# A change to a kernel

A Trainium2 kernel in Tile. Each change is traced through the code before it is run; then its result is given, and at the end why.

## The inputs

From the reference program:

~~~python
D_MODEL = 1024
BATCH = 1
SEQ = 1024
DEPTH = 1
SB_HEADS = 8
SB_HEAD_DIM = 64
MLA_HEADS = 8
QK_NOPE_DIM = 64
QK_ROPE_DIM = 32
V_HEAD_DIM = 64
Q_LORA_RANK = 256
KV_LORA_RANK = 128
SB_WIDTH = SB_HEADS * SB_HEAD_DIM
MLA_WIDTH = MLA_HEADS * V_HEAD_DIM
D_MIX = SB_WIDTH + MLA_WIDTH
IN_COLS = 3 * SB_WIDTH + Q_LORA_RANK + KV_LORA_RANK + QK_ROPE_DIM
D_FF = 2816
CONV_WIDTH = 3
PLE_DIM = 256
Q_BLOCK = 128
ROPE_THETA = 10000.0
NORM_EPS = 1e-6
MAX_POS_OFFSET = 4096
kernel_name = 'hybrid_stickbreak_mla_block'
_drawn_inputs = setup_inputs
def setup_inputs(seed: int = 0) -> dict:
    key = jax.random.key(seed)
    ks = jax.random.split(key, 24)
    f32 = jnp.float32
    def normal(k, shape, scale):
        return jax.random.normal(k, shape, f32) * scale
    def gain(k, shape):
        return 1.0 + 0.05 * jax.random.normal(k, shape, f32)
    L = DEPTH
    x = normal(ks[0], (BATCH, SEQ, D_MODEL), 1.0)
    p = normal(ks[1], (DEPTH, BATCH, SEQ, PLE_DIM), 1.0)
    offsets = jax.random.randint(ks[2], (BATCH, 1), 0, MAX_POS_OFFSET, dtype=jnp.int32)
    positions = offsets + jnp.arange(SEQ, dtype=jnp.int32)[None, :]
    return {
        'x': x,
        'p': p,
        'positions': positions,
        'w_in': normal(ks[3], (L, D_MODEL, IN_COLS), D_MODEL ** -0.5),
        'g_pre_mix': gain(ks[4], (L, D_MODEL)),
        'g_q_lat': gain(ks[5], (L, Q_LORA_RANK)),
        'w_q_up': normal(ks[6], (L, Q_LORA_RANK, MLA_HEADS * (QK_NOPE_DIM + QK_ROPE_DIM)), Q_LORA_RANK ** -0.5),
        'g_kv_lat': gain(ks[7], (L, KV_LORA_RANK)),
        'w_kv_up': normal(ks[8], (L, KV_LORA_RANK, MLA_HEADS * (QK_NOPE_DIM + V_HEAD_DIM)), KV_LORA_RANK ** -0.5),
        'g_grp_sb': gain(ks[9], (L, SB_WIDTH)),
        'g_grp_mla': gain(ks[10], (L, MLA_WIDTH)),
        'w_o': normal(ks[11], (L, D_MIX, D_MODEL), D_MIX ** -0.5),
        'g_post_mix': gain(ks[12], (L, D_MODEL)),
        'g_pre_ffn': gain(ks[13], (L, D_MODEL)),
        'w_up': normal(ks[14], (L, D_MODEL, 2 * D_FF), D_MODEL ** -0.5),
        'conv_w': normal(ks[15], (L, CONV_WIDTH, 2 * D_FF), CONV_WIDTH ** -0.5),
        'conv_b': normal(ks[16], (L, 2 * D_FF), 0.01),
        'w_down': normal(ks[17], (L, D_FF, D_MODEL), D_FF ** -0.5),
        'g_post_ffn': gain(ks[18], (L, D_MODEL)),
        'w_ple': normal(ks[19], (L, PLE_DIM, D_MODEL), PLE_DIM ** -0.5),
        'g_ple_gate': gain(ks[20], (L, D_MODEL)),
        'w_ple_gate': normal(ks[21], (L, D_MODEL, D_MODEL), D_MODEL ** -0.5),
        'b_ple_gate': normal(ks[22], (L, D_MODEL), 0.01),
        'g_post_ple': gain(ks[23], (L, D_MODEL)),
    }
def setup_inputs(seed=0):
    import zlib
    import numpy as np
    out = dict(_drawn_inputs(seed))
    spreads = {}
    factors = {'conv_b': 7.687, 'g_ple_gate': 6.068, 'b_ple_gate': 64.0}
    for name, (base, spread) in spreads.items():
        noise = np.random.default_rng([zlib.crc32(name.encode()), seed]).standard_normal(out[name].shape)
        drawn = base * np.exp(spread * noise) if base else spread * noise
        out[name] = __import__('jax').numpy.asarray(drawn.astype(out[name].dtype))
    for name, factor in factors.items():
        out[name] = (out[name] * factor).astype(out[name].dtype)
    return out
~~~

## The kernel

This version passes the check below. Parts that the changes do not touch are left out, as marked.

~~~python
import math
from contextlib import ExitStack
import concourse.bass as bass
import concourse.tile as tile
from concourse import mybir
from concourse.masks import make_identity
from concourse._compat import with_exitstack
F32 = mybir.dt.float32
F32R = mybir.dt.float32r
I32 = mybir.dt.int32
AF = mybir.ActivationFunctionType
ALU = mybir.AluOpType
AX = mybir.AxisListType
BF16 = mybir.dt.bfloat16
PSUM = bass.MemoryType.PSUM
P = 128
S = 1024
D = 1024
NT = 8
NK = 8
H = 512
HD = 64
DFF = 2816
NCH = DFF // P
EPS = 1e-6
NEG = -1.0e30
QL = 256
KVL = 128
ROPE = 32
LAT = QL + KVL + ROPE
# ... lines 31 to 38 stand in the diff
NORM_GROUPS = (((0, 1), (2, 3)), ((0, 1, 2, 3),))
NORM_ACT = ((1, 3), ())
@with_exitstack
def tile_hybrid_block(ctx: ExitStack, tc: tile.TileContext, a: dict, out: bass.AP):
    nc = tc.nc
    act, dve, pool, pe, sp = nc.scalar, nc.vector, nc.gpsimd, nc.tensor, nc.sync
    const = ctx.enter_context(tc.tile_pool(name="const", bufs=1))
    stage = ctx.enter_context(tc.tile_pool(name="stage", bufs=1))
    dram = ctx.enter_context(tc.tile_pool(name="dram", bufs=1, space=bass.MemoryType.DRAM))
    o_dram = dram.tile([8, P, S], F32, name="o_dram")
    x1_dram = dram.tile([NT, P, D], F32, name="x1_dram")
    e_dram = dram.tile([NT, P, D], F32, name="e_dram")
    lat_dram = dram.tile([P, NT, LAT], F32, name="lat_dram")
    q_dram = dram.tile([4, P, NT, 2 * QW], F32, name="q_dram")
# ... lines 53 to 58 stand in the diff
    ones_r = const.tile([P, 2], F32R, name="ones_r")
    mask_sb = const.tile([P, P], F32R, name="mask_sb")
    mask_ml = const.tile([P, P], F32R, name="mask_ml")
    one_f = const.tile([P, 2], F32, name="one_f")
    dve.memset(one_f, 1.0)
    dve.tensor_copy(ident_r, ident)
    dve.tensor_copy(ones_r, one_f)
    def load_const(name, shape, dt=F32):
        t = const.tile(shape, dt, name="c_" + name)
        pool.dma_start(t, a[name])
        return t
    uid = [0]
    def nm(s):
        uid[0] += 1
        return f"{s}_{uid[0]}"
    def split(h, l, src, gain=None, on_pool=False):
        if gain is None:
            act.copy(h, src)
            (pool if on_pool else dve).tensor_tensor(l, src, h, ALU.subtract)
        else:
            act.activation(h, src, AF.Copy, scale=gain)
            dve.scalar_tensor_tensor(l, src, gain, h, ALU.mult, ALU.subtract)
    def load_w(src, width=512):
        w = stage.tile([P, 512], F32, tag="ws", name=nm("ws"), bufs=3)
        dst = w[:, :width]
        if len(src.shape) == 3:
            dst = dst.rearrange("p (a b) -> p a b", a=src.shape[1])
        sp.dma_start(dst, src)
        return w
    def split_w(src, width=512, gain=None, on_pool=False, where=None):
        w = load_w(src, width)
        wh = (where or stage).tile([P, 512], F32R, tag="wh", name=nm("wh"), bufs=4)
        wl = (where or stage).tile([P, 512], F32R, tag="wl", name=nm("wl"), bufs=4)
        split(wh[:, :width], wl[:, :width], w[:, :width], gain, on_pool)
        return wh, wl
    def mm3(ps, lh, ll, rh, rl, start, stop):
        pe.matmul(ps, lh, rh, start=start, stop=False)
        pe.matmul(ps, lh, rl, start=False, stop=False)
        pe.matmul(ps, ll, rh, start=False, stop=stop)
    def rstd_dve(small, ssq, count, n, tag, bufs=None):
# ... lines 99 to 101 left out
        dve.tensor_scalar(m, ssq, 1.0 / count, EPS, ALU.mult, ALU.add)
        dve.tensor_scalar(y, m.bitcast(I32), -0.5, float(0x5F3759DF), ALU.mult, ALU.add)
        y = y.bitcast(F32)
        for _ in range(3):
# ... lines 106 to 123 left out
    class Fill:
# ... lines 125 to 128 left out
        def add(self, g, later=0):
            self.gens.append((g, later))
        def one(self):
            g, later = self.gens[0]
            tc.cur_priority += later
            try:
                r = next(g)
                self.free = r is not None
                if r == "wait":
# ... lines 138 to 142 left out
        def step(self, amount=1.0):
            self.credit = self.credit + amount if self.gens else 0.0
            while self.credit >= 1.0 and self.gens:
                self.credit -= 1.0
                self.one()
# ... lines 148 to 151 left out
        def drain(self):
            while self.gens:
                self.one()
            self.credit = 0.0
    fill = Fill()
    prepare = Fill()
    now = {}
    def bank():
        return now["bank"]()
    def tmp(dt=F32):
        return now["tmp"](dt)
    big_a = ctx.enter_context(tc.tile_pool(name="big_a", bufs=2, reuse_waits="tile"))
    sb_scope = ExitStack()
    scope_b = ExitStack()
    big_b = scope_b.enter_context(tc.tile_pool(name="big_b", bufs=2, reuse_waits="tile"))
    ata = sb_scope.enter_context(tc.tile_pool(name="attn_a", bufs=1, side="right",
                                              reuse_waits="tile"))
    hTh = [p_.tile([P, 4, S], F32R, tag="b", name=nm("hTh")) for p_ in (big_a, big_b)]
    hTl = [p_.tile([P, 4, S], F32R, tag="b", name=nm("hTl")) for p_ in (big_a, big_b)]
    def sb_tiles(c):
        ks = [ata.tile([P, S], F32R, tag=tag, name=nm(tag), bufs=2) for tag in ("ka", "kb")]
# ... lines 173 to 176 left out
    def project(ci, consume, ths=(0, 1), ws=None):
        ws = ws or [split_w(w_in_block(ci, k4)) for k4 in range(2)]
        for th in ths:
            ps = bank()
            for k in range(NK):
                wh, wl = ws[k // 4]
# ... lines 183 to 191 left out
    def to_q(tiles):
        def consume(th, ps):
# ... lines 194 to 198 left out
            for e in range(2):
                q, z = tiles["q"][e], tiles["qz"][e][th]
                split(z[hs[e], :], q[hs[e], sl], ps[hs[e], :])
                act.copy(q[hs[1 - e], sl], ps[hs[e], :])
        return consume
    def to_k(tiles):
        def consume(th, ps):
            sl = slice(th * H, th * H + H)
            for e in range(2):
                k = tiles["k"][e]
                split(k[hs[e], sl], k[hs[1 - e], sl], ps[hs[e], :])
        return consume
    def to_v(tiles):
        def consume(th, ps):
            vr = ata.tile([P, H], F32, tag="vt", name=nm("vt"), bufs=2)
            act.copy(vr, ps)
            p2 = bank()
# ... lines 216 to 218 left out
            js = slice(th * 4, th * 4 + 4)
            for e in range(2):
                vt = tiles["v"][e]
                split(vt[:, js, 0:HD], vt[:, js, HD:2 * HD], pv[:, :, e, :])
        return consume
    pairs = [sb_tiles(0)]
    with tc.tile_pool(name="pre", bufs=1) as pre, \
            tc.tile_pool(name="prep", bufs=8, space=PSUM, reuse_waits="tile") as prep:
        def pbank(tag, bufs):
            return prep.tile([P, H], F32, tag=tag, name=nm("pm"), bufs=bufs)
        now["bank"] = lambda: pbank("mm", 5)
        xs = []
        def load_x(ts):
            for t in ts:
                xt = pre.tile([P, D], F32, tag="xt", name=nm("xt"), bufs=6)
                sp.dma_start(xt, a["x"][t * P:(t + 1) * P, :])
                xs.append(xt)
        load_x(range(4))
        first = [load_w(w_in_block(4, 0)), load_w(w_in_block(4, 1)), load_w(w_in_block(8, 0))]
        load_x(range(4, 6))
        g_pre_mix = load_const("g_pre_mix", [P, NK])
        posi = pre.tile([P, NT], I32, name="posi")
        pool.dma_start(posi, a["positions"])
        invf = pre.tile([P, 16], F32, name="invf")
        pool.dma_start(invf, a["inv_freq"].to_broadcast([P, 16]))
        g_lat = load_const("g_lat", [P, 3])
        g_grp = load_const("g_grp", [P, NK])
# ... lines 246 to 252 stand in the diff
            pool.affine_select(out=mf, in_=mf, compare_op=op_, fill=NEG, base=0,
                               pattern=[[-1, P]], channel_multiplier=1)
            dve.tensor_copy(dst, mf)
        def normed(th):
            for ts in NORM_GROUPS[th]:
                n = len(ts)
                ssq = pre.tile([P, n], F32, tag=f"ssq{n}", name=nm("ssq"), bufs=2)
                for i, t in enumerate(ts):
                    junk = pre.tile([P, D], BF16, tag="junk", name=nm("junk"), bufs=1)
                    act.activation(junk, xs[th * 4 + t], AF.Square, accum_out=ssq[:, i:i + 1])
                r = rstd_dve(pre, ssq, D, n, f"rx{n}", 2)
                for i, t in enumerate(ts):
                    x_ = xs[th * 4 + t]
                    if t in NORM_ACT[th]:
                        act.activation(x_, x_, AF.Copy, scale=r[:, i:i + 1])
                    else:
                        dve.tensor_scalar(x_, x_, r[:, i:i + 1], None, ALU.mult)
            for k in range(NK):
# ... lines 271 to 274 left out
                sl = slice(th * H, th * H + H)
                split(hTh[k // 4][:, k % 4, sl], hTl[k // 4][:, k % 4, sl], ps,
                      g_pre_mix[:, k:k + 1])
        def split_of(w):
            wh = stage.tile([P, 512], F32R, tag="wh", name=nm("wh"), bufs=4)
            wl = stage.tile([P, 512], F32R, tag="wl", name=nm("wl"), bufs=4)
            split(wh, wl, w, None, True)
            return wh, wl
# ... lines 283 to 286 left out
        rest = 2 * math.pi
        for bits in (9, 9, 9):
            e = math.floor(math.log2(rest))
            q = 2.0 ** (e - bits + 1)
            c = math.floor(rest / q) * q
            parts.append(c)
            rest -= c
        parts.append(rest)
        def rotary():
# ... lines 296 to 298 left out
            for dst, off in ((sin_t, 0.0), (cos_t, 0.25)):
                kk = pre.tile([P, NT, 16], F32, tag="kk", name=nm("kk"), bufs=1)
# ... lines 301 to 304 left out
                src = ang
                for c in parts:
# ... lines 307 to 309 left out
                    src = rr
# ... lines 311 to 349 left out
        for _ in project(4, to_k(pairs[0]), (0,), kws):
            pass
        for _ in project(8, to_v(pairs[0]), (0,), vws):
# ... lines 353 to 361 left out
        for _ in project(4, to_k(pairs[0]), (1,), kws):
            pass
        for _ in project(8, to_v(pairs[0]), (1,), vws):
            pass
    atb = sb_scope.enter_context(tc.tile_pool(name="attn_b", bufs=1, side="right",
                                              reuse_waits="tile"))
# ... lines 368 to 373 left out
    def weighted_sum(u, p_, ptr, pav, rate):
        g, w, v = u["g"], u["w"], u["v"]
        av = pav.tile([P, H], F32, tag="av", name=nm("av"))
        last = 4 * g + 3
# ... lines 378 to 387 left out
            th = p_.tile([P, H], F32R, tag="th", name=nm("th"), bufs=2)
# ... lines 389 to 413 left out
        for _ in start(units[0]):
# ... lines 415 to 428 left out
    def psum(name, bufs, side="left"):
        cm = tc.tile_pool(name=name, bufs=bufs, space=PSUM, side=side, reuse_waits="tile")
        return cm, cm.__enter__()
    def one_bank(pool_, tag):
        return pool_.tile([P, H], F32, tag=tag, name=nm(tag))
    def cycle(makers):
        n = [0]
        def make():
            n[0] += 1
            return makers[(n[0] - 1) % len(makers)]()
        return make
    ptr = ctx.enter_context(tc.tile_pool(name="ptr", bufs=2, space=PSUM, reuse_waits="tile"))
    pav = ctx.enter_context(tc.tile_pool(name="pav", bufs=1, space=PSUM, reuse_waits="tile"))
    ppj = ctx.enter_context(tc.tile_pool(name="ppj", bufs=1, space=PSUM, reuse_waits="tile"))
    x_cm, px = psum("px", 2)
    y_cm, py = psum("py", 2, "right")
    now["bank"] = cycle([lambda: one_bank(ppj, "pj")] + [lambda: one_bank(px, "pj")] * 2)
    now["tmp"] = lambda dt: atb.tile([P, H], dt, tag="lt", name=nm("lt"), bufs=4)
    def latent_t(j, th, lh, ll):
        src = tmp().rearrange("p (t c) -> p t c", t=4)
        sp.dma_start(src, lat_dram[:, th * 4:th * 4 + 4, j * P:(j + 1) * P])
        ps = bank()
# ... lines 451 to 453 left out
    def mla_prepare(kv_only):
        if kv_only:
# ... lines 456 to 468 left out
            for th in range(2):
# ... lines 470 to 477 left out
                for c in range(4):
# ... lines 479 to 481 left out
                    ks = tmp()
# ... lines 483 to 494 left out
        for th in range(2):
# ... lines 496 to 500 left out
        for th in range(2):
# ... lines 502 to 525 left out
        for _ in z:
# ... lines 527 to 535 left out
        z = u["tiles"]
# ... lines 537 to 558 left out
    def sb_pre(u):
        c, g, e = u["c"], u["g"], u["e"]
        if e == 0 and g == 0:
            fill.drain()
# ... lines 563 to 570 left out
        u["tiles"] = pairs[c]
# ... lines 572 to 582 left out
    fill.drain()
    scope_b.close()
    x_cm.__exit__(None, None, None)
    mq_cm = tc.tile_pool(name="mla_q", bufs=1, reuse_waits="tile")
    mq = mq_cm.__enter__()
    x_cm, px = psum("px2", 1)
    now["bank"] = lambda: one_bank(ppj, "pj")
    sb_scope.close()
    shared = tc.tile_pool(name="shared", bufs=1, side="right", reuse_waits="tile")
    sh = shared.__enter__()
    def gain_row(name):
        t = sh.tile([P, D], F32, tag="gb", name=nm(name), bufs=2)
        sp.dma_start(t, a[name].to_broadcast([P, D]))
        return t
    def halves(p_):
        return [p_.tile([P, NK, H], F32R, tag="b", name=nm("bh")) for _ in range(2)]
    def group_ssq(src, sq, s, ps):
        act.activation(sq, src, AF.Square)
        dve.tensor_reduce(s[0], sq.rearrange("p c t -> p t c"), AX.X, ALU.add)
        split(s[1], s[2], s[0])
        pe.matmul(ps[:, :2], s[1], ones_r, start=True, stop=False)
        pe.matmul(ps[:, :2], s[2], ones_r, start=False, stop=True)
    def o_tile(c0, t):
        src = tmp().rearrange("p (c t) -> p c t", c=4)
        sp.dma_start(src, o_dram[c0:c0 + 4, :, t * P:(t + 1) * P].rearrange("c p t -> p c t"))
        return src
    def group_rstd(c0, ts):
        n = len(ts)
        ssm = sh.tile([P, n], F32, tag=f"ssm{n}", name=nm("ssm"))
        for j, t in enumerate(ts):
            src = o_tile(c0, t)
            sq = tmp().rearrange("p (c t) -> p c t", c=4)
            s_ = [sh.tile([P, P], dt, tag=f"s{i}", name=nm("s"))
                  for i, dt in enumerate((F32, F32R, F32R))]
            ps = bank()
            group_ssq(src, sq, s_, ps)
            dve.tensor_copy(ssm[:, j:j + 1], ps[:, 0:1])
            yield True
        return rstd_dve(sh, ssm, 512, n, f"rg{n}")
    def group_product(c0, ts, consume):
        for dh in range(2):
            ds_ = slice(dh * 512, dh * 512 + 512)
            wo = [split_w(a["w_o"][(c0 + c) * P:(c0 + c + 1) * P, ds_], 512,
                          g_grp[:, c0 + c:c0 + c + 1], where=now.get("wo")) for c in range(4)]
            yield True
            for j, t in enumerate(ts):
                src = o_tile(c0, t)
                oh = tmp(F32R).rearrange("p (c t) -> p c t", c=4)
                ol = tmp(F32R).rearrange("p (c t) -> p c t", c=4)
                act.copy(oh, src)
                pool.tensor_tensor(ol, src, oh, ALU.subtract)
                yield True
                ps = bank()
                for c in range(4):
                    pe.matmul(ps, oh[:, c], wo[c][0], start=c == 0, stop=False)
                    pe.matmul(ps, oh[:, c], wo[c][1], start=False, stop=False)
                yield
                for c in range(4):
# ... lines 641 to 651 stand in the diff
        rm = yield from group_rstd(4, ts)
        def consume(j, t, ds_, dh, ps):
            r = rows[j][:, ds_]
            dve.scalar_tensor_tensor(r, ps, rm[:, j:j + 1], r, ALU.mult, ALU.add)
        yield from group_product(4, ts, consume)
        hd_ = (slice(0, H), slice(H, D))
        def rstd_rows():
            ssq = sh.tile([P, 4], F32, tag="ssq", name=nm("ssq"), bufs=2)
            for j in range(4):
                junk = tmp().bitcast(BF16)
                act.activation(junk, rows[j], AF.Square, accum_out=ssq[:, j:j + 1])
            return rstd_dve(sh, ssq, D, 4, "rn", 2)
        r = rstd_rows()
        for j, t in enumerate(ts):
            dve.scalar_tensor_tensor(rows[j], rows[j], r[:, j:j + 1], g_post_mix, ALU.mult,
                                     ALU.mult)
            for h_ in hd_:
                xt = tmp()
                sp.dma_start(xt, a["x"][t * P:(t + 1) * P, h_])
                pool.tensor_tensor(rows[j][:, h_], rows[j][:, h_], xt, ALU.add)
            pool.dma_start(x1_dram[t], rows[j])
            yield "chain"
        r = rstd_rows()
        for j in range(4):
            for k4, h_ in enumerate(hd_):
                n = tmp()
                dve.scalar_tensor_tensor(n, rows[j][:, h_], r[:, j:j + 1], g_pre_ffn[:, h_],
                                         ALU.mult, ALU.mult)
# ... lines 680 to 688 stand in the diff
        pt = []
        for i in range(2):
            t0 = th * H + i * 256
            pt.append(tmp().rearrange("p (t d) -> p t d", t=2))
            sp.dma_start(pt[i], a["p"][t0:t0 + 256, :].rearrange("(t p) d -> p t d", p=P))
        for j in range(2):
            ps = bank()
            for t in range(4):
                pe.transpose(ps[:, t * P:(t + 1) * P],
                             pt[t // 2][:, t % 2, j * P:(j + 1) * P], ident)
            split(z[2 * j], z[2 * j + 1], ps)
        yield True
        for t in range(4):
            tk = slice(t * P, t * P + P)
            for i in range(2):
                ps = bank()
# ... lines 705 to 707 left out
                es = tmp()
                act.copy(es, ps)
                pool.dma_start(e_dram[th * 4 + t, :, i * 512:(i + 1) * 512], es)
                yield True
    def embed_early():
        z = big_a.tile([P, 4, H], F32R, tag="b", name="pe")
        yield from embed(0, [z[:, i] for i in range(4)])
    def embed_late():
        yield from embed(1, [sh.tile([P, H], F32R, tag=x, name=nm("pe"), bufs=b)
                             for x, b in (("y0", 1), ("y1", 1), ("raw", 1), ("t2", 6))])
    def by_turns(a_, b_, rate):
        credit = 0.0
        for r in a_:
            credit += rate if r == "chain" else 0.0
            yield r
            while credit >= 1.0:
# ... lines 724 to 812 stand in the diff
        def mt(tag, shape, dt, bufs):
            i = turn.get(tag, 0)
            turn[tag] = (i + 1) % bufs
            p_ = mq if i < (2 if tag == "ld" else 1) else ml
            return p_.tile(shape, dt, tag=f"{tag}{i}", name=nm(tag))
        loads = {}
        qs_ = {}
        vs_ = {}
        def load_q(pr):
            g, c = pr // 4, pr % 4
            t = mt("qld", [P, 4, 2 * QW], F32, 2)
            sp.dma_start(t, q_dram[c, :, 4 * g:4 * g + 4, :])
            loads["q", pr] = t
        def load_k(pr):
            g, c = pr // 4, pr % 4
            n = (g + 1) * H
            for e in range(2):
                t = mt("ld", [P, S], F32, 3)
                sp.dma_start(t[:HD, :n], k_dram[c, e * HD:(e + 1) * HD, :n])
                if 2 * pr + e - 8 * g < 3:
                    sp.dma_start(t[HD:QW, :n], kr_dram[:, :n])
                loads["k", 2 * pr + e] = t
        def load_v(pr):
# ... lines 836 to 838 left out
            sp.dma_start(t[:, :n], v_dram[:, :n, c * P:(c + 1) * P])
            loads["v", pr] = t
        def make_k(n):
            t = loads.pop(("k", n))
            g = n // 8
            rows = QW if n - 8 * g < 3 else HD
            w = (g + 1) * H
            h, l = kts[n % 3]
            act.copy(h[:rows, :w], t[:rows, :w])
            yield
            pool.tensor_tensor(l[:rows, :w], t[:rows, :w], h[:rows, :w], ALU.subtract)
            yield
        def make_v(n):
# ... lines 852 to 854 left out
            src = t[:, :j, e * HD:(e + 1) * HD]
            act.copy(z[:, :j, :HD], src)
            pool.tensor_tensor(z[:, :j, HD:], src, z[:, :j, :HD], ALU.subtract)
# ... lines 858 to 871 left out
        def ml_pre(u):
            n, e = u["n"], u["e"]
            pr = n // 2
            prepare.drain()
# ... lines 876 to 894 left out
            first = n == 0
            u["w"] = {i: (mq if first else ml).tile([P, (i + 1) * P], F32, tag=f"w{i % 4}",
                                                    name=nm(f"w{i}"), bufs=1 if first else 2)
                      for i in range(4 * g, 4 * g + 4)}
            if n == 8:
                y_cm[0].__exit__(None, None, None)
                y_cm[0], py_[0] = psum("py2", 1, "right")
        y_cm = [y_cm]
        py_ = [py]
        whole = lambda p_: p_.tile([P, 2, H], F32, tag="sc2", name=nm("sc"))
        part = lambda: one_bank(py, "sc").rearrange("p (a b) -> p a b", a=1)
        score = (cycle([part, part, lambda: whole(px)]),
                 cycle([lambda: whole(px), lambda: whole(py_[0])]))
        def ml_softmax(u):
# ... lines 909 to 911 left out
            for i in range(4 * g, 4 * g + 4):
                n = (i + 1) * P
                qs = slice((i - 4 * g) * P, (i - 4 * g) * P + P)
                sc = score[g]()
                ps = pieces(n)
                for m, (c0, c1) in enumerate(ps):
                    dst = sc[:, m, :c1 - c0]
                    pe.matmul(dst, qh[:QW, qs], kh[:QW, c0:c1], start=True, stop=False)
                    pe.matmul(dst, qh[:QW, qs], kl[:QW, c0:c1], start=False, stop=False)
                    pe.matmul(dst, ql[:QW, qs], kh[:QW, c0:c1], start=False, stop=c1 < n)
                    if c1 == n:
                        masked(dst, mask_ml)
                np_ = len(ps)
                al = sc[:, :np_, :n // np_]
                mx = stage.tile([P, 1], F32, tag="mx", name=nm("mx"), bufs=4)
                dve.tensor_reduce(mx, al, AX.XY, ALU.max, negate=True)
                act.activation(w[i].rearrange("p (a b) -> p a b", a=np_), al, AF.Exp, bias=mx,
                               accum_out=sm[:, i % 4:i % 4 + 1])
                prepare.step()
                fill.step(ML_RATE[g])
                yield
            rs = stage.tile([P, 4], F32, tag="rs", name=nm("rs"), bufs=2)
            dve.reciprocal(rs, sm)
# ... lines 935 to 941 stand in the diff
                g = u["g"]
                pool.dma_start(o_dram[4 + u["c"] // 2, :, g * H:(g + 1) * H], u["out"])
# ... lines 944 to 950 stand in the diff
        g_post_mix = gain_row("g_post_mix")
        g_pre_ffn = gain_row("g_pre_ffn")
        for z in (make_k(0), make_q(0), make_k(1)):
            for _ in z:
                pass
# ... lines 956 to 972 stand in the diff
        t = rg.tile([P, D], F32, tag="gb", name=nm(name), bufs=3)
        sp.dma_start(t, a[name].to_broadcast([P, D]))
        return t
    def row_tile(s="row"):
        return rp.tile([P, D], F32, tag="row", name=nm(s), bufs=4)
    def xl_tile(src, n=D):
        t = rp.tile([P, n], F32, tag="xl", name=nm("xl"), bufs=4)
        sp.dma_start(t, src)
        return t
    def row_rstd(src):
        ssq = rp.tile([P, 1], F32, tag="ssq", name=nm("ssq"), bufs=4)
        junk = rp.tile([P, D], BF16, tag="junk", name=nm("junk"), bufs=1)
        act.activation(junk, src, AF.Square, accum_out=ssq)
        return rstd_dve(rp, ssq, D, 1, "rn", 4)
    def norm_transposed(row, t, dst):
        r = row_rstd(row)
        xs_ = rp.tile([P, D], F32, tag="xs", name=nm("xs"), bufs=2)
        dve.tensor_scalar(xs_, row, r, None, ALU.mult)
        for k4 in range(2):
            ps = one_bank(ptr, "tr")
            for k in range(4):
                kk = k4 * 4 + k
                pe.transpose(ps[:, k * P:(k + 1) * P], xs_[:, kk * P:(kk + 1) * P], ident)
            d = [z[:, k4 * 4:k4 * 4 + 4, t * P:(t + 1) * P] for z in dst]
            split(d[0], d[1], ps.rearrange("p (k t) -> p k t", k=4))
    def residual(row, xt, gain, dst):
        r = row_rstd(row)
# ... lines 1000 to 1027 stand in the diff
            banks = [bank() for _ in range(4)]
            for c in range(NCH):
# ... lines 1030 to 1036 stand in the diff
            for t in range(4):
                if t % 2:
                    act.copy(rows[t][:, ds_], banks[t])
                else:
                    dve.tensor_copy(rows[t][:, ds_], banks[t])
        nt = halves((big_a, big_c)[th])
        def finish():
            for t in range(4):
                xt = xl_tile(x1_dram[th * 4 + t])
                residual(rows[t], xt, g_post_ffn, x1_dram[th * 4 + t])
                yield
                norm_transposed(rows[t], t, nt)
# ... lines 1049 to 1062 stand in the diff
    wg = {}
    def gate_weights():
        for dh in range(2):
            for k in range(NK):
                src = a["w_ple_gate"][k * P:(k + 1) * P, dh * 512:dh * 512 + 512]
                if len(wg) < 4:
                    wg[dh, k] = split_w(src, 512, g_ple_gate[:, k:k + 1])
                else:
                    w = stage.tile([P, 512], F32, tag="ws", name=nm("ws"), bufs=3)
                    sp.dma_start(w, src)
                    wh = gp.tile([P, 512], F32R, tag=f"gh{dh}{k}", name=nm("gh"))
                    wl = gp.tile([P, 512], F32R, tag=f"gl{dh}{k}", name=nm("gl"))
                    split(wh, wl, w, g_ple_gate[:, k:k + 1])
                    wg[dh, k] = (wh, wl)
                yield
    gw = gate_weights()
    for t in range(NT):
        nt = nts[t // 4]
        tk = slice((t % 4) * P, (t % 4) * P + P)
        ge = row_tile("ge")
        if t == 4:
            fill.drain()
        cuts = (0, 512, D) if t < NT - 1 else (0, 512, 768, D)
        ssq = rp.tile([P, 4], F32, tag="sqs", name=nm("sqs"), bufs=2)
        for n, (c0, c1) in enumerate(zip(cuts, cuts[1:])):
# ... lines 1088 to 1090 left out
            ps = bank()
            for k in range(NK):
                if t == 0:
                    next(gw)
                wh, wl = wg[dh, k]
                mm3(ps[:, :w], nt[0][:, k, tk], nt[1][:, k, tk], wh[:, o:o + w], wl[:, o:o + w],
                    k == 0, k == NK - 1)
            y = ge[:, c0:c1]
            dve.tensor_tensor(y, ps[:, :w], bg[:, c0:c1], ALU.add)
            act.activation(y, y, AF.Sigmoid)
            dve.tensor_tensor(y, y, et, ALU.mult)
            junk = rp.tile([P, H], BF16, tag="jnk", name=nm("junk"), bufs=1)
            act.activation(junk[:, :w], y, AF.Square, accum_out=ssq[:, n:n + 1])
            pool.tensor_tensor(y, y, gpp[:, c0:c1], ALU.mult)
            fill.step()
# ... lines 1106 to 1167 left out
~~~

## The check

Each version is built for the chip and then run in the instruction-level simulator with its race detector on. The run must end, and the outputs must be finite and agree with the reference within bounds. A version can fail by a data race, a semaphore race, a deadlock, NaN or inf, wrong values, a read of memory that it has not written, or a refusal by the build. The simulator fills memory that was never written with NaN and refuses most reads of bytes that still belong to an earlier tile. Tile gives a tile its slot at its first write; tiles of one tag take their slots in the order in which the code first writes them, while other ready work may be reordered; a deadlock over slots is found when the kernel is built.

## Change 1, to the kernel above

~~~diff
--- before.py
+++ after.py
@@ -31,8 +31,8 @@
 QW = 96
 MLA_SCALE = 96.0 ** -0.5
 SB_RATE = 0.75
-ML_RATE = (1.2, 0.8)
-WO_RATE = (1.0, 1.5)
+ML_RATE = (1.2, 1.15)
+WO_RATE = (0.2, 1.5)
 AHEAD = 0.9
 EMB_RATE = 1.0
 LATER = (500, 0, 0, 2000)
@@ -53,6 +53,11 @@
     k_dram = dram.tile([4, P, S], F32, name="k_dram")
     kr_dram = dram.tile([ROPE, S], F32, name="kr_dram")
     v_dram = dram.tile([P, NT, H], F32, name="v_dram")
+    part_dram = dram.tile([4, P, D], F32, name="part_dram")
+    n0_dram = dram.tile([4, 2, P, H], F32, name="n0_dram")
+    p1_dram = dram.tile([NCH, P, H], F32, name="p1_dram")
+    u_dram = dram.tile([NCH, P, H], F32, name="u_dram")
+    f_dram = dram.tile([NCH, P, S], F32, name="f_dram")
     ident = const.tile([P, P], F32, name="ident")
     make_identity(nc, ident)
     ident_r = const.tile([P, P], F32R, name="ident_r")
@@ -246,7 +251,6 @@
         g_ple_gate = load_const("g_ple_gate", [P, NK])
         conv_w = load_const("conv_w", [P, 2 * NCH, 3])
         conv_b = load_const("conv_b", [P, 2 * NCH])
-        halo = const.tile([P, 2 * NCH, 2], F32, name="halo")
         for op_, dst in ((ALU.is_gt, mask_sb), (ALU.is_ge, mask_ml)):
             mf = pre.tile([P, P], F32, name=nm("mf"))
             pool.memset(mf, 0.0)
@@ -641,11 +645,14 @@
                     pe.matmul(ps, ol[:, c], wo[c][0], start=False, stop=c == 3)
                 consume(j, t, ds_, dh, ps)
                 yield True
-    def out_proj_sb(th, rows):
+    def out_proj_sb(th, rows=None):
         ts = range(th * 4, th * 4 + 4)
         rsb = yield from group_rstd(0, ts)
         def consume(j, t, ds_, dh, ps):
-            act.activation(rows[j][:, ds_], ps, AF.Copy, scale=rsb[:, j:j + 1])
+            dst = rows[j][:, ds_] if rows else tmp()
+            act.activation(dst, ps, AF.Copy, scale=rsb[:, j:j + 1])
+            if not rows:
+                pool.dma_start(part_dram[j, :, ds_], dst)
         yield from group_product(0, ts, consume)
     def out_proj_mla(th, rows, h2):
         ts = range(th * 4, th * 4 + 4)
@@ -680,9 +687,45 @@
                 ps = bank() if th == 0 else one_bank(ptr, "tr")
                 for k in range(4):
                     pe.transpose(ps[:, k * P:(k + 1) * P], n[:, k * P:(k + 1) * P], ident)
-                d = [z[:, k4 * 4:k4 * 4 + 4, j * P:(j + 1) * P] for z in h2]
-                split(d[0], d[1], ps.rearrange("p (k t) -> p k t", k=4))
-                yield "chain"
+                if th == 0:
+                    raw = tmp()
+                    act.copy(raw, ps)
+                    pool.dma_start(n0_dram[j, k4], raw)
+                    d = [z[:, k4 * 4:k4 * 4 + 4, j * P:(j + 1) * P] for z in h2]
+                    split(d[0], d[1], ps.rearrange("p (k t) -> p k t", k=4))
+                    yield "chain"
+                elif k4 == 0:
+                    ps0 = ps
+                else:
+                    yield from combined(j, ps0, ps, h2)
+    def combined(j, b12, b22, ts_):
+        def out(i, src, on_pool=False):
+            d = [z[:, :, j * P:(j + 1) * P] for z in ts_[i]]
+            split(d[0], d[1], src.rearrange("p (k t) -> p k t", k=4), None, on_pool)
+        def raw(k4):
+            t = tmp()
+            sp.dma_start(t, n0_dram[j, k4])
+            return t
+        b11 = raw(0)
+        t1 = tmp()
+        dve.tensor_tensor(t1, b12, b11, ALU.subtract)
+        s22 = tmp()
+        act.copy(s22, b22)
+        t2 = tmp()
+        pool.tensor_tensor(t2, s22, t1, ALU.subtract)
+        t3 = tmp()
+        dve.tensor_tensor(t3, s22, b12, ALU.subtract)
+        out("t1", t1, True)
+        yield "chain"
+        out("t3", t3)
+        b21 = raw(1)
+        t4 = tmp()
+        pool.tensor_tensor(t4, b21, t2, ALU.subtract)
+        out("t2", t2)
+        out("b22", b22)
+        yield "chain"
+        out("t4", t4, True)
+        yield "chain"
     def embed(th, z):
         wple = [[split_w(a["w_ple"][k * P:(k + 1) * P, i * 512:(i + 1) * 512])
                  for k in range(2)] for i in range(2)]
@@ -724,89 +767,33 @@
                 credit -= 1.0
                 yield next(b_, True)
         yield from b_
-    def f_tile(c):
-        def two(p_, tag, bufs, first):
-            if (c - first) % 2 == 0:
-                f_tile.t = p_.tile([P, 2, H], F32, tag=tag, name=nm("f"), bufs=bufs)
-            return f_tile.t[:, (c - first) % 2]
-        if c < 8:
-            return two(sh, "s4", 4, 0)
-        if c < 14:
-            return sh.tile([P, H], F32, tag="t2", name=nm("f"), bufs=6)
-        if c < 18:
-            return now["f"](c)
-        return two(sh, "gb", 2, 18)
-    def ffn_up(th, h2, f):
-        nh, nl = h2
-        todo = [(v * NCH + c, k4) for c in range(NCH) for v in range(2) for k4 in range(2)]
+    def up_block(v, c, k4):
+        return a["w_up"][v * NCH + c, :, k4 * 4:k4 * 4 + 4, :]
+    def up_product(ps, w, b, start):
+        for k in range(4):
+            ks = slice(k * P, k * P + P)
+            pe.matmul(ps, w[0][:, ks], b[0][:, k], start=start and k == 0, stop=False)
+            pe.matmul(ps, w[0][:, ks], b[1][:, k], start=False, stop=False)
+        yield
+        for k in range(4):
+            ks = slice(k * P, k * P + P)
+            pe.matmul(ps, w[1][:, ks], b[0][:, k], start=False, stop=k == 3)
+    def up_first(h2):
+        todo = [(c, k4) for c in range(NCH) for k4 in range(2)]
         ready = []
-        def ahead(n):
-            while len(ready) < n and todo:
-                ci, k4 = todo.pop(0)
-                ready.append(split_w(a["w_up"][ci, :, k4 * 4:k4 * 4 + 4, :], 512, None,
-                                     now.get("light")))
         for c in range(NCH):
-            ys = []
-            while c >= 14 and "f" not in now or c >= 18 and "last" not in now:
-                yield "wait"
-            fc = f_tile(c)
-            for v in range(2):
-                ci = v * NCH + c
-                ps = bank()
-                for k4 in range(2):
-                    ahead(3)
-                    wh, wl = ready.pop(0)
-                    for k in range(4):
-                        kk = k4 * 4 + k
-                        pe.matmul(ps, wh[:, k * P:(k + 1) * P], nh[:, kk], start=kk == 0,
-                                  stop=False)
-                        pe.matmul(ps, wh[:, k * P:(k + 1) * P], nl[:, kk], start=False, stop=False)
-                    yield
-                    for k in range(4):
-                        kk = k4 * 4 + k
-                        pe.matmul(ps, wl[:, k * P:(k + 1) * P], nh[:, kk], start=False,
-                                  stop=kk == NK - 1)
-                    if k4 == 0:
-                        yield
-                y = sh.tile([P, H], F32, tag=f"y{v}", name=nm("y"))
-                if now.get("light"):
-                    raw = sh.tile([P, H], F32, tag="raw", name=nm("raw"), bufs=1)
-                    act.copy(raw, ps)
-                    ps = raw
-                    pool.tensor_scalar(y, ps, conv_w[:, ci, 2:3], conv_b[:, ci:ci + 1], ALU.mult,
-                                       ALU.add)
-                else:
-                    act.activation(y, ps, AF.Identity, bias=conv_b[:, ci:ci + 1],
-                                   scale=conv_w[:, ci, 2:3])
-                dve.scalar_tensor_tensor(y[:, 1:], ps[:, :H - 1], conv_w[:, ci, 1:2], y[:, 1:],
-                                         ALU.mult, ALU.add)
-                dve.scalar_tensor_tensor(y[:, 2:], ps[:, :H - 2], conv_w[:, ci, 0:1], y[:, 2:],
-                                         ALU.mult, ALU.add)
-                if th == 0:
-                    act.copy(halo[:, ci], ps[:, H - 2:])
-                else:
-                    dve.scalar_tensor_tensor(y[:, 0:1], halo[:, ci, 1:2], conv_w[:, ci, 1:2],
-                                             y[:, 0:1], ALU.mult, ALU.add)
-                    dve.scalar_tensor_tensor(y[:, 0:2], halo[:, ci], conv_w[:, ci, 0:1],
-                                             y[:, 0:2], ALU.mult, ALU.add)
-                ys.append(y)
-                if v == 0:
-                    yield True
-            if now.get("light"):
-                act.activation(fc, ys[0], AF.Square)
-                dve.tensor_scalar(fc, fc, 0.044715, 1.0, ALU.mult, ALU.add)
-                pool.tensor_tensor(fc, fc, ys[0], ALU.mult)
-                act.activation(fc, fc, AF.Tanh, scale=math.sqrt(2.0 / math.pi))
-                dve.scalar_tensor_tensor(fc, fc, 1.0, ys[0], ALU.add, ALU.mult)
-                dve.scalar_tensor_tensor(fc, fc, 0.5, ys[1], ALU.mult, ALU.mult)
-            else:
-                act.activation(ys[0], ys[0], AF.Gelu_apprx_tanh)
-                dve.tensor_tensor(fc, ys[0], ys[1], ALU.mult)
-            f.append(fc)
-            yield True
+            ps = bank()
+            for k4 in range(2):
+                while len(ready) < 3 and todo:
+                    ready.append(split_w(up_block(0, todo[0][0], todo.pop(0)[1])))
+                b = [z[:, k4 * 4:k4 * 4 + 4] for z in h2]
+                yield from up_product(ps, ready.pop(0), b, k4 == 0)
+                t = tmp()
+                act.copy(t, ps)
+                pool.dma_start((p1_dram, u_dram)[k4][c], t)
+                yield True if k4 else None
     with tc.tile_pool(name="mla", bufs=1, side="right", reuse_waits="tile") as ml:
         now["tmp"] = lambda dt: sh.tile([P, H], dt, tag="t2", name=nm("t2"), bufs=6)
-        now["light"] = True
         kts = [[(mq if i < 2 else ml).tile([P, S], F32R, name=nm("kt")) for _ in range(2)]
                for i in range(3)]
         turn = {}
@@ -935,7 +922,6 @@
             u["rs"] = [stage.tile([P, 4], F32R, tag="rs" + x, name=nm("rs"), bufs=2) for x in "hl"]
             dve.tensor_copy(u["rs"][0], rs)
             dve.tensor_tensor(u["rs"][1], rs, u["rs"][0], ALU.subtract)
-        f0 = []
         h2 = []
         def ml_post(u):
             if u["e"] == 1:
@@ -944,7 +930,7 @@
             if u["n"] == 7:
                 h2.append(halves(big_a))
                 fill.add(by_turns(out_proj_mla(0, rows0, h2[0]), embed_late(), EMB_RATE), LATER[2])
-                fill.add(ffn_up(0, h2[0], f0), LATER[3])
+                fill.add(up_first(h2[0]), LATER[3])
         load_k(0)
         load_q(0)
         load_v(0)
@@ -956,17 +942,95 @@
         rows0 = [sh.tile([P, D], F32, tag="s4", name=nm("row"), bufs=4) for _ in range(4)]
         fill.add(out_proj_sb(0, rows0), LATER[1])
         fill.add(embed_early(), LATER[1])
+        fill.add(out_proj_sb(1), LATER[1])
         units = [{"n": n, "c": n % 8, "e": n % 2, "g": n // 8, "pre": ml_pre, "post": ml_post}
                  for n in range(16)]
         run_units(units, ml_softmax, ml, ptr, pav, ML_RATE)
         fill.settle()
-        now["light"] = False
     mq_cm.__exit__(None, None, None)
     x_cm.__exit__(None, None, None)
     y_cm[0].__exit__(None, None, None)
     px = ctx.enter_context(tc.tile_pool(name="px3", bufs=2, space=PSUM, reuse_waits="tile"))
     py = ctx.enter_context(tc.tile_pool(name="py3", bufs=2, space=PSUM, side="right",
                                         reuse_waits="tile"))
+    now["bank"] = cycle([lambda: one_bank(px, "mm"), lambda: one_bank(py, "mm"),
+                         lambda: one_bank(pav, "av"), lambda: one_bank(px, "mm"),
+                         lambda: one_bank(py, "mm"), lambda: one_bank(ppj, "pj")])
+    tp_cm = tc.tile_pool(name="tp", bufs=1, reuse_waits="tile")
+    tp = tp_cm.__enter__()
+    tb = {i: [tp.tile([P, 4, H], F32R, name=i + x) for x in "hl"]
+          for i in ("t1", "t2", "t3", "t4", "b22")}
+    with tc.tile_pool(name="wo", bufs=1, side="right", reuse_waits="tile") as wo_:
+        now["wo"] = wo_
+        rows1 = [sh.tile([P, D], F32, tag="s4", name=nm("row"), bufs=4) for _ in range(4)]
+        for j in range(4):
+            sp.dma_start(rows1[j], part_dram[j])
+        for r in out_proj_mla(1, rows1, tb):
+            fill.step(WO_RATE[r == "chain"])
+        fill.drain()
+    shared.__exit__(None, None, None)
+    with tc.tile_pool(name="up", bufs=1, side="right", reuse_waits="tile") as up:
+        slots = [big_a.tile([P, NK, H], F32R, tag="b", name=nm("ws")) for _ in range(2)]
+        turn = [0]
+        def up_split(src, on_pool):
+            i = turn[0] % NK
+            turn[0] += 1
+            w = [z[:, i] for z in slots]
+            split(w[0], w[1], src, None, on_pool)
+            return w
+        def up_tile(tag, n, bufs):
+            return up.tile([P, n], F32, tag=tag, name=nm(tag), bufs=bufs)
+        def up_weights(c):
+            w = []
+            for v, k4 in ((1, 0), (1, 1), (0, 0), (0, 1)):
+                t = up_tile("wr", 512, 6)
+                sp.dma_start(t.rearrange("p (a b) -> p a b", a=4), up_block(v, c, k4))
+                w.append(t)
+            a21, a22, a11, a12 = w
+            s = [up_tile("s", 512, 4) for _ in range(4)]
+            pool.tensor_tensor(s[0], a21, a22, ALU.add)
+            pool.tensor_tensor(s[1], s[0], a11, ALU.subtract)
+            pool.tensor_tensor(s[2], a11, a21, ALU.subtract)
+            pool.tensor_tensor(s[3], a12, s[1], ALU.subtract)
+            return {6: up_split(s[1], False), 5: up_split(s[0], False), 7: up_split(s[2], True),
+                    4: up_split(a22, True), 3: up_split(s[3], True)}
+        def conv(v, c, u):
+            y = up_tile(f"y{v}", S, 2)
+            ci = v * NCH + c
+            act.activation(y, u, AF.Identity, bias=conv_b[:, ci:ci + 1], scale=conv_w[:, ci, 2:3])
+            for d in (1, 2):
+                dve.scalar_tensor_tensor(y[:, d:], u[:, :S - d], conv_w[:, ci, 2 - d:3 - d],
+                                         y[:, d:], ALU.mult, ALU.add)
+            return y
+        w_next = up_weights(0)
+        for c in range(NCH):
+            w = w_next
+            p1 = up_tile("p1", H, 2)
+            sp.dma_start(p1, p1_dram[c])
+            u = [up_tile(f"u{v}", S, 2) for v in range(2)]
+            sp.dma_start(u[0][:, :H], u_dram[c])
+            if c + 1 < NCH:
+                w_next = up_weights(c + 1)
+            py_, pz_ = bank(), bank()
+            q = [up_tile(f"q{i}", H, 2) for i in range(2)]
+            def times(ps, i, b, start):
+                for _ in up_product(ps, w[i], tb[b], start):
+                    pass
+            times(py_, 6, "t2", True)
+            dve.tensor_tensor(q[0], p1, py_, ALU.add)
+            times(pz_, 5, "t1", True)
+            times(py_, 7, "t3", False)
+            dve.tensor_tensor(q[1], p1, py_, ALU.add)
+            dve.tensor_tensor(u[1][:, H:], q[1], pz_, ALU.add)
+            times(py_, 4, "t4", False)
+            dve.tensor_tensor(u[1][:, :H], p1, py_, ALU.add)
+            times(pz_, 3, "b22", False)
+            dve.tensor_tensor(u[0][:, H:], q[0], pz_, ALU.add)
+            y = [conv(v, c, u[v]) for v in range(2)]
+            act.activation(y[0], y[0], AF.Gelu_apprx_tanh)
+            dve.tensor_tensor(y[0], y[0], y[1], ALU.mult)
+            pool.dma_start(f_dram[c], y[0])
+    tp_cm.__exit__(None, None, None)
     big_c = ctx.enter_context(tc.tile_pool(name="big_c", bufs=2, reuse_waits="tile"))
     rp = ctx.enter_context(tc.tile_pool(name="rows", bufs=1, reuse_waits="tile"))
     def bcast(name):
@@ -1000,28 +1064,11 @@
         dve.scalar_tensor_tensor(row, row, r, gain, ALU.mult, ALU.mult)
         dve.tensor_tensor(row, row, xt, ALU.add)
         pool.dma_start(dst, row)
-    now["bank"] = cycle([lambda: one_bank(px, "mm"), lambda: one_bank(py, "mm"),
-                         lambda: one_bank(pav, "av"), lambda: one_bank(px, "mm"),
-                         lambda: one_bank(py, "mm"), lambda: one_bank(ppj, "pj")])
-    now["tmp"] = lambda dt: rp.tile([P, H], dt, tag="xl", name=nm("xl"), bufs=4)
-    h2.append(halves(big_c))
-    frest = tc.tile_pool(name="frest", bufs=1, side="right", reuse_waits="tile")
-    fr = frest.__enter__()
-    now["f"] = lambda c: fr.tile([P, H], F32, tag=f"f{c}", name=nm("f"))
-    with tc.tile_pool(name="wo", bufs=1, side="right", reuse_waits="tile") as wo_:
-        now["wo"] = wo_
-        rows1 = [row_tile() for _ in range(4)]
-        for _ in out_proj_sb(1, rows1):
-            fill.step(WO_RATE[0])
-        for _ in out_proj_mla(1, rows1, h2[1]):
-            fill.step(WO_RATE[1])
     fpool = tc.tile_pool(name="fp", bufs=1, side="right", reuse_waits="tile")
     fp = fpool.__enter__()
-    now["last"] = True
     rg = ctx.enter_context(tc.tile_pool(name="gains", bufs=1, reuse_waits="tile"))
     g_post_ffn = bcast("g_post_ffn")
-    fill.drain()
-    def ffn_down(th, f):
+    def ffn_down(th):
         rows = [row_tile("fd") for _ in range(4)]
         for dh in range(2):
             ds_ = slice(dh * 512, dh * 512 + 512)
@@ -1030,7 +1077,9 @@
                 wh, wl = split_w(a["w_down"][c * P:(c + 1) * P, ds_])
                 fh = fp.tile([P, H], F32R, tag="fh", name=nm("fh"), bufs=2)
                 fl = fp.tile([P, H], F32R, tag="fl", name=nm("fl"), bufs=2)
-                split(fh, fl, f[c])
+                fr = fp.tile([P, H], F32, tag="fr", name=nm("fr"), bufs=4)
+                sp.dma_start(fr, f_dram[c, :, th * H:th * H + H])
+                split(fh, fl, fr)
                 for t in range(4):
                     tk = slice(t * P, t * P + P)
                     mm3(banks[t], fh[:, tk], fl[:, tk], wh, wl, c == 0, c == NCH - 1)
@@ -1049,14 +1098,8 @@
                 yield
         fill.add(finish())
         return nt
-    nts = [ffn_down(0, f0)]
-    f1 = []
-    for z in ffn_up(1, h2[1], f1):
-        fill.step(0.12)
-    nts.append(ffn_down(1, f1))
+    nts = [ffn_down(th) for th in range(2)]
     fpool.__exit__(None, None, None)
-    frest.__exit__(None, None, None)
-    shared.__exit__(None, None, None)
     bg = bcast("b_ple_gate")
     gpp = bcast("g_post_ple")
     gp = ctx.enter_context(tc.tile_pool(name="gp", bufs=1, side="right", reuse_waits="tile"))
~~~

### Trace

1. Diff, in order.
 - Rates: `ML_RATE[1]` 0.8→1.15, `WO_RATE[0]` 1.0→0.2.
 - DRAM tiles: `part_dram`, `n0_dram`, `p1_dram`, `u_dram`, `f_dram`; `halo` goes.
 - `out_proj_sb` may write through `tmp()` to `part_dram`.
 - `out_proj_mla`: th 0 also stores raw transposes; th 1 calls `combined`, which fills ten `tb` tiles.
 - `f_tile` and `ffn_up` go; `up_block`, `up_product`, `up_first` come, with tags ws/wh/wl, t2 and one bank.
 - Fill list: `out_proj_sb(1)` and `up_first(h2[0])`.
 - `tp` pool, `wo` block, then `up` pool with `slots` in `big_a`, `up_split`, `up_weights`, `conv` and a chunk loop.
 - `ffn_down` loads `f_dram` into tag `fr`.

2. Is the algebra right? Rows A1, A2 are v=0, 1; columns are k4. `s[0]`=A21+A22, `s[1]`=s0−A11, `s[2]`=A11−A21, `s[3]`=A12−s1. t1=B12−B11, t2=B22−t1, t3=B22−B12, t4=B21−t2. Expected: C22=P1+P6+P7+P5, C21=P1+P6+P7+A22·t4 (with this sign), C12=P1+P6+P5+P3. The `py_` chain is P6, then +P7, then +P4; `pz_` is P5, then +P3. `u[1][:, H:]`=q1+pz, `u[1][:, :H]`=p1+py, `u[0][:, H:]`=q0+pz all match. The scheme itself is sound.

3. `up_first`: for c=0, k4=0 starts with `start and k == 0`, and `act.copy(t, ps)` stores A11·B11 to `p1_dram`. k4=1 has start False and on hardware adds, giving C11 for `u_dram`. The Trainium skill's PSUM page states that on hardware a synchronised read of a partial sum in mid-group is allowed and that `last_mm` has no observable effect, so on hardware reading and then continuing is legal.

4. Could a bank held by `up_first` in the `wo` loop form a cycle? `out_proj_mla(1)` gives 4 yields in `group_rstd` (banks 0–3) and the fifth at the weights. At 0.2 each, the first fill step falls at yield 5 and takes cycle position 4 (`py`, two slots). Its chunk ends at yield 20. Before that the outer code asks positions 5, 0, 1, 2, 3 at yields 7, 10, 13, 16, 20. Position 1 uses the other `py` slot, whose holder from yield 2 is finished. The next chunk takes position 5 (`ppj`) at yield 25, and the outer code asks only 0 and 1 afterwards, at 26 and 29. The later "chain" part uses `ptr`. No cycle arises.

5. `combined`: `ps0` and `ps` take both `ptr` slots; the last read of `b12` is t3, that of `b22` is `out("b22", b22)`, both before the next j. On tag t2 (6 slots), b11 dies at t1, and t1, s22, t2, t3, b21, t4 are six tiles for six slots. Operands: `dve.tensor_tensor(t1, b12, b11...)` and t3 have one PSUM input each; both Pool subtractions read SBUF only; `out` with on_pool has t1 or t4, in SBUF. Legal.

6. DRAM handoffs: `part_dram[j, :, ds_]` is written for j 0..3 and both dh by `out_proj_sb(1)`, which sits before `up_first` in the list; `rows1` reads come later in program order. `n0_dram[j, k4]` is written at th 0 for 4×2 and read at th 1 in the same indices. `fill.drain()` completes all 22 chunks of `up_first` before `p1_dram[c]` is read. `f_dram` is written whole, [P, S], before `ffn_down`. Each first read has its writer.

7. Space in the `up` block: `tp` 10×8=80 KiB, `big_a` 32, stage ws/wh/wl 6+8+8=22, `up` 12+8+16+4+16+8=64, const about 3: about 201 against roughly 208. In the `wo` block: 80+32+22, shared about 44, wo 16, const 3: about 197. Neither printed sum exceeds the space; stage tags in omitted lines cannot be added.

8. The weight ring. `slots` are two `[P, NK, H]` tiles (hi, lo), thus NK=8 positions. `i = turn[0] % NK` hands one out per `up_split`, and the dict in `up_weights` calls it five times: keys 6, 5, 7, 4, 3. Before the loop, `up_weights(0)` takes positions 6→0, 5→1, 7→2, 4→3, 3→4, and turn is 5.

9. Trip c=0: `w = w_next` keeps views of positions 0–4. Then `w_next = up_weights(c + 1)` runs before any `times`. It writes 6→5, 5→6, 7→7, then turn 8 and 9 wrap: 4→0 and 3→1. Are these calls deferred until c=0 has been multiplied? `up_split` calls `split` at once, which issues `act.copy(h, src)` immediately; nothing is a generator here. Would the framework give the ring a fresh slot? No: both are views of one `slots` tile first written long ago, so dependencies follow code order only, and the matmul must wait for the later write.

10. `times(py_, 6, "t2", True)` at c=0 therefore reads position 0, which now holds A22 of chunk 1, not S2 of chunk 0. `times(pz_, 5, "t1", True)` reads position 1, holding S4 of chunk 1. Middle trip c=10: its five start at turn 50, positions 2,3,4,5,6; chunk 11 starts at turn 55: 7,0,1,2,3. Positions 2 and 3, again keys 6 and 5, are overwritten. Last trip c=21 has no prefetch after it, so it alone is intact. Two live sets need 10 positions; 8 exist.

11. Is the effect finite and large? All bytes are written finite weights. P6 enters C12, C21 and C22, and P5 enters C12 and C22, so three of four output blocks are wrong in 21 of 22 chunks, by a whole product of unrelated weights. The post-FFN norm rescales rows but does not restore them. The accesses are ordered, hence no race report; the ring's writes after reads wait on earlier matmuls already in program order, hence no cycle.

12. `ffn_down`: `fr` has four slots, is loaded and split in order; `f_dram[c, :, th * H:th * H + H]` is [P, H], matching. `conv` spans S with shifts over the whole row, so `halo` is not needed.

13. Ranking: the ring overwrite is certain on every schedule and touches nearly every chunk. Space is the only remaining doubt, and the printed sums fit. The forecast is that the kernel builds, runs to the end without a race, and gives finite values far from the reference.

Verdict before the run: it gives wrong values (chance of passing: 3 in 100).

### Result

The version deadlocked.

~~~text
DeadlockException: Deadlock detected!
Tile xl_3284_13913 (needed by I-13914, InstDMACopy from kernel.py::1044) is waiting for a slot of tag 'xl' of pool 'rows' (bufs=4); all of that tag's slots are held by xl_3207_13640, xl_3240_13743, xl_3275_13858, xl_3281_13880.
Tile fd_2926_12553 (needed by I-13089, InstTensorCopy from kernel.py::1088) is waiting for a slot of tag 'row' of pool 'rows' (bufs=4); all of that tag's slots are held by fd_2648_11475, fd_2649_11476, fd_2650_11477, fd_2925_12552.
Tile fh_3084_13150 (needed by I-13154, InstTensorCopy from kernel.py::81) is waiting for a slot of tag 'fh' of pool 'fp' (bufs=2); all of that tag's slots are held by fh_3072_13102, fh_3078_13126.
Tile wh_3094_13194 (needed by I-13196, InstTensorCopy from kernel.py::81) is waiting for a slot of tag 'wh' of pool 'stage' (bufs=4); all of that tag's slots are held by wh_3070_13098, wh_3076_13122, wh_3082_13146, wh_3088_13170.
Tile av_3068_13095 (needed by I-13117, InstMatmult from kernel.py::100) is waiting for a slot of tag 'av' of pool 'pav' (bufs=1); all of that tag's slots are held by av_2930_12557.
Tile fr_3110_13248 (needed by I-13249, InstDMACopy from kernel.py::1081) is waiting for a slot of tag 'fr' of pool 'fp' (bufs=4); all of that tag's slots are held by fr_3086_13152, fr_3092_13176, fr_3098_13200, fr_3104_13224.
Tile ws_3111_13264 (needed by I-13265, InstDMACopy from kernel.py::91) is waiting for a slot of tag 'ws' of pool 'stage' (bufs=3); all of that tag's slots are held by ws_3093_13192, ws_3099_13216, ws_3105_13240.
If the tiles on a line above must be live at the same time, raise bufs= for their tag or give some of them another tag.
  line 1207, in kernel: with tile.TileContext(nc, schedule_with_timeline_sim=True) as tc:
~~~

## Why change 1 failed

Another version passed the same check. Against the failing version (the hunks that bear on the fault; 3 others are left out):

~~~diff
--- before.py
+++ after.py
@@ -1083,6 +1087,7 @@
                 for t in range(4):
                     tk = slice(t * P, t * P + P)
                     mm3(banks[t], fh[:, tk], fl[:, tk], wh, wl, c == 0, c == NCH - 1)
+                fill.step(0.4)
             for t in range(4):
                 if t % 2:
                     act.copy(rows[t][:, ds_], banks[t])
~~~

`ffn_down(0)` ends with `fill.add(finish())`. That generator makes the last reads of the four `fd` rows. Before the change, `for z in ffn_up(1, h2[1], f1): fill.step(0.12)` ran it between the two down products. Those lines were removed, and `nts = [ffn_down(th) for th in range(2)]` steps nothing.

The second call asks for four more tiles of tag `row`, which has `bufs=4`. The message shows `fd_2648`, `fd_2649` and `fd_2650` still holding slots beside `fd_2925`, so `fd_2926` waits. The remaining `finish` of half 0 is traced only by the gate loop's `fill.step()`, behind gate tiles of tag `xl`. By the name numbers, `xl_3207` is likely the first gate operand `et`. It is held until `ge` is computed, yet `ge` is a `row` tile queued behind `fd_2926`. The next `xl` tile, likely one of `finish`, cannot get a slot, so the old rows never end. The waits on `av`, `fh`, `wh`, `fr` and `ws` follow from the blocked bank copies.

The repair adds `fill.step(0.4)` per chunk. The 22 chunks of the first `dh` pass give 8 resumes (8.8 credit). The two printed yields for each of four rows need 8, so the old rows are finished in the code before the new rows are first written. That cures the cycle.

On a chip. The build stops while the instructions are being ordered, so no program exists and nothing reaches a chip.

The trace in hindsight. Step 12 closed `ffn_down` after looking only at `fr` and its shape, and step 13 named space as the only remaining doubt. Neither listed what the removed `ffn_up(1, ...)` loop had been driving. The step assumed that two consecutive calls could share `rows = [row_tile("fd") for _ in range(4)]`. The printed `bufs=4`, `fill.add(finish())` and the next drain, `if t == 4: fill.drain()`, show eight rows wanted from four slots, with the releases traced after gate tiles that use the same tags. Step 11's "hence no cycle" held for the ring only.

The ring fault of steps 8 to 10 recounts correctly: five positions per chunk, two chunks live, and `turn[0] % NK` gives eight. It would overwrite positions 0 and 1 at c=0. It is a second fault, not run, since the build stopped first. The passing version agrees with the reference, so it presumably mends this in a hunk that is not printed.

To carry over. When a change removes a loop that steps a deferred generator, find where that generator is resumed next and check whether tiles it must release are requested before that point. Count the live tiles of the tag across both calls against `bufs`.
